# Low parts of the embedding projection weight moved from the vector engine to the Pool engine, in half-size pieces with rescaled semaphore counts

A Trainium2 kernel in raw Bass, reviewed for correctness before it was run.

## The reference

~~~python
import jax
import jax.numpy as jnp
from jax import lax
import numpy as np
D_MODEL = 1024
BATCH = 1
SEQ = 1024
DEPTH = 1
GRID_W = 64
N_MIXERS = 3
HEAD_DIM = 64
D_FF = 4 * D_MODEL
D_PLE = 256
NA_HEADS = D_MODEL // HEAD_DIM
NA_KH_MAX = 8
NA_KW = 16
GQA_HEADS = D_MODEL // HEAD_DIM
GQA_KV_HEADS = GQA_HEADS // 4
GQA_GROUP = GQA_HEADS // GQA_KV_HEADS
Q_BLOCK = 128
ROPE_THETA = 10000.0
ML_HEADS = 8
ML_DV = D_MODEL // ML_HEADS
ML_DQK = ML_DV // 2
ML_CHUNK = 64
N_A = (DEPTH + N_MIXERS - 1) // N_MIXERS
N_B = (DEPTH + N_MIXERS - 2) // N_MIXERS
N_C = DEPTH // N_MIXERS
DN_ALPHA = (2 * DEPTH) ** 0.25
DN_BETA = (8 * DEPTH) ** -0.25
EPS = 1e-6
kernel_name = 'hybrid_natten_gqa_mlstm_encoder'
def layer_norm(x, g, b):
    xf = x.astype(jnp.float32)
    mu = jnp.mean(xf, -1, keepdims=True)
    var = jnp.mean(jnp.square(xf - mu), -1, keepdims=True)
    return ((xf - mu) * lax.rsqrt(var + EPS) * g.astype(jnp.float32) + b.astype(jnp.float32)).astype(x.dtype)
def rms_norm(x, g):
    xf = x.astype(jnp.float32)
    return xf * lax.rsqrt(jnp.mean(jnp.square(xf), -1, keepdims=True) + EPS) * g.astype(jnp.float32)
def neighborhood_attention(x, w_qkv, rpb, w_o):
    bsz, seq, _ = x.shape
    rows = seq // GRID_W
    kh = min(NA_KH_MAX, rows)
    qkv = (x @ w_qkv).reshape(bsz, rows, GRID_W, 3, NA_HEADS, HEAD_DIM)
    q = qkv[:, :, :, 0] * HEAD_DIM ** -0.5
    k = qkv[:, :, :, 1]
    v = qkv[:, :, :, 2]
    col = np.arange(GRID_W)
    c0 = np.clip(col - NA_KW // 2, 0, GRID_W - NA_KW)
    col_in = (col[None, :] >= c0[:, None]) & (col[None, :] < c0[:, None] + NA_KW)
    dc = np.clip(col[None, :] - col[:, None], 1 - NA_KW, NA_KW - 1) + NA_KW - 1
    def row_block(r):
        r0 = jnp.clip(r - kh // 2, 0, rows - kh)
        q_r = lax.dynamic_index_in_dim(q, r, axis=1, keepdims=False)
        k_b = lax.dynamic_slice_in_dim(k, r0, kh, axis=1)
        v_b = lax.dynamic_slice_in_dim(v, r0, kh, axis=1)
        s = jnp.einsum('bqhd,bakhd->bhqak', q_r, k_b, preferred_element_type=jnp.float32)
        dr = r0 + jnp.arange(kh) - r + NA_KH_MAX - 1
        bias = rpb[:, dr[None, :, None], dc[:, None, :]].astype(jnp.float32)
        s = jnp.where(col_in[:, None, :], s + bias, -jnp.inf)
        pr = jax.nn.softmax(s, axis=(-2, -1))
        return jnp.einsum('bhqak,bakhd->bqhd', pr.astype(v.dtype), v_b)
    out = lax.map(row_block, jnp.arange(rows))
    return jnp.moveaxis(out, 0, 1).reshape(bsz, seq, D_MODEL) @ w_o
def axial_rope_tables(seq):
    t = jnp.arange(seq)
    row = (t // GRID_W).astype(jnp.float32)
    col = (t % GRID_W).astype(jnp.float32)
    n_pairs = HEAD_DIM // 4
    inv = ROPE_THETA ** (-jnp.arange(n_pairs, dtype=jnp.float32) / n_pairs)
    ang = jnp.concatenate([row[:, None] * inv, col[:, None] * inv], -1)
    return jnp.cos(ang), jnp.sin(ang)
def apply_rope(x, cos, sin):
    shape = (x.shape[1],) + (1,) * (x.ndim - 3) + (cos.shape[-1],)
    c = cos.reshape(shape)
    s = sin.reshape(shape)
    x0, x1 = x[..., 0::2], x[..., 1::2]
    return jnp.stack([x0 * c - x1 * s, x0 * s + x1 * c], -1).reshape(x.shape)
def gqa_axial(x, w_qkv, q_norm, k_norm, w_o):
    bsz, seq, _ = x.shape
    kvd = GQA_KV_HEADS * HEAD_DIM
    qkv = x @ w_qkv
    q = qkv[..., :D_MODEL].reshape(bsz, seq, GQA_KV_HEADS, GQA_GROUP, HEAD_DIM)
    k = qkv[..., D_MODEL:D_MODEL + kvd].reshape(bsz, seq, GQA_KV_HEADS, HEAD_DIM)
    v = qkv[..., D_MODEL + kvd:].reshape(bsz, seq, GQA_KV_HEADS, HEAD_DIM)
    cos, sin = axial_rope_tables(seq)
    q = (apply_rope(rms_norm(q, q_norm), cos, sin) * HEAD_DIM ** -0.5).astype(x.dtype)
    k = apply_rope(rms_norm(k, k_norm), cos, sin).astype(x.dtype)
    n_blk = seq // Q_BLOCK
    qb = jnp.moveaxis(q.reshape(bsz, n_blk, Q_BLOCK, GQA_KV_HEADS, GQA_GROUP, HEAD_DIM), 1, 0)
    def block(q_blk):
        s = jnp.einsum('bqkgd,bskd->bkgqs', q_blk, k, preferred_element_type=jnp.float32)
        pr = jax.nn.softmax(s, axis=-1)
        return jnp.einsum('bkgqs,bskd->bqkgd', pr.astype(v.dtype), v)
    out = lax.map(block, qb)
    return jnp.moveaxis(out, 0, 1).reshape(bsz, seq, D_MODEL) @ w_o
def mlstm_scan(q, k, v, log_i, log_f):
    bsz, nh, seq, dqk = q.shape
    dv = v.shape[-1]
    nc, L = seq // ML_CHUNK, ML_CHUNK
    qc, kc, vc = [jnp.moveaxis(a.reshape(bsz, nh, nc, L, a.shape[-1]), 2, 0) for a in (q, k, v)]
    ic, fc = [jnp.moveaxis(a.reshape(bsz, nh, nc, L), 2, 0) for a in (log_i, log_f)]
    tri = jnp.tril(jnp.ones((L, L), bool))
    def step(carry, xs):
        C, n, m = carry
        q_, k_, v_, li, lf = xs
        b = jnp.cumsum(lf, axis=-1)
        d = jnp.where(tri, b[..., :, None] - b[..., None, :] + li[..., None, :], -jnp.inf)
        inter = b + m[..., None]
        m_t = jnp.maximum(jnp.max(d, -1), inter)
        w = jnp.exp(d - m_t[..., None])
        s_inter = jnp.exp(inter - m_t)
        qk = jnp.einsum('bhtd,bhsd->bhts', q_, k_) * w
        num = s_inter[..., None] * jnp.einsum('bhtd,bhdv->bhtv', q_, C) + jnp.einsum('bhts,bhsv->bhtv', qk, v_)
        den = s_inter * jnp.einsum('bhtd,bhd->bht', q_, n) + jnp.sum(qk, -1)
        h = num / jnp.maximum(jnp.abs(den), jnp.exp(-m_t))[..., None]
        b_last = b[..., -1]
        g = b_last[..., None] - b + li
        m_new = jnp.maximum(b_last + m, jnp.max(g, -1))
        decay = jnp.exp(b_last + m - m_new)
        wk = jnp.exp(g - m_new[..., None])[..., None] * k_
        C_new = decay[..., None, None] * C + jnp.einsum('bhsd,bhsv->bhdv', wk, v_)
        n_new = decay[..., None] * n + jnp.sum(wk, -2)
        return (C_new, n_new, m_new), h
    init = (jnp.zeros((bsz, nh, dqk, dv), jnp.float32), jnp.zeros((bsz, nh, dqk), jnp.float32),
            jnp.zeros((bsz, nh), jnp.float32))
    _, h = lax.scan(step, init, (qc, kc, vc, ic, fc))
    return jnp.moveaxis(h, 0, 2).reshape(bsz, nh, seq, dv)
def mlstm_mixer(x, w_in, b_gates, norm_g, w_o):
    bsz, seq, _ = x.shape
    qk_w = ML_HEADS * ML_DQK
    z = x @ w_in
    def heads(a, dh):
        return a.reshape(bsz, seq, ML_HEADS, dh).transpose(0, 2, 1, 3).astype(jnp.float32)
    q = heads(z[..., :qk_w], ML_DQK) * ML_DQK ** -0.5
    k = heads(z[..., qk_w:2 * qk_w], ML_DQK)
    v = heads(z[..., 2 * qk_w:2 * qk_w + D_MODEL], ML_DV)
    o = jax.nn.sigmoid(z[..., 2 * qk_w + D_MODEL:2 * qk_w + 2 * D_MODEL].astype(jnp.float32))
    gates = (z[..., 2 * qk_w + 2 * D_MODEL:].astype(jnp.float32) + b_gates.astype(jnp.float32))
    gates = gates.reshape(bsz, seq, 4, ML_HEADS).transpose(2, 0, 3, 1)
    i_fw, f_fw, i_bw, f_bw = gates[0], gates[1], gates[2], gates[3]
    h_fw = mlstm_scan(q, k, v, i_fw, jax.nn.log_sigmoid(f_fw))
    flip = lambda a: jnp.flip(a, axis=2)
    h_bw = flip(mlstm_scan(flip(q), flip(k), flip(v), flip(i_bw), flip(jax.nn.log_sigmoid(f_bw))))
    h = (h_fw + h_bw).transpose(0, 2, 1, 3)
    h = rms_norm(h, norm_g.reshape(ML_HEADS, ML_DV)).reshape(bsz, seq, D_MODEL)
    return (o * h).astype(x.dtype) @ w_o
def setup_inputs(seed: int = 0) -> dict:
    key = jax.random.key(seed)
    ks = jax.random.split(key, 24)
    f32 = jnp.float32
    def dense(k, shape, scale=1.0):
        return jax.random.normal(k, shape, f32) * (shape[-2] ** -0.5) * scale
    def gain(k, shape):
        return 1.0 + 0.02 * jax.random.normal(k, shape, f32)
    def small(k, shape):
        return 0.02 * jax.random.normal(k, shape, f32)
    x = jax.random.normal(ks[0], (BATCH, SEQ, D_MODEL), f32)
    p = jax.random.normal(ks[1], (DEPTH, BATCH, SEQ, D_PLE), f32)
    na_scale = jnp.concatenate([jnp.ones((2 * D_MODEL,), f32), jnp.full((D_MODEL,), DN_BETA, f32)])
    na_w_qkv = dense(ks[2], (N_A, D_MODEL, 3 * D_MODEL)) * na_scale
    na_rpb = small(ks[3], (N_A, NA_HEADS, 2 * NA_KH_MAX - 1, 2 * NA_KW - 1))
    na_w_o = dense(ks[4], (N_A, D_MODEL, D_MODEL), DN_BETA)
    kvd = GQA_KV_HEADS * HEAD_DIM
    gq_scale = jnp.concatenate([jnp.ones((D_MODEL + kvd,), f32), jnp.full((kvd,), DN_BETA, f32)])
    gq_w_qkv = dense(ks[5], (N_B, D_MODEL, D_MODEL + 2 * kvd)) * gq_scale
    gq_q_norm = gain(ks[6], (N_B, HEAD_DIM))
    gq_k_norm = gain(ks[7], (N_B, HEAD_DIM))
    gq_w_o = dense(ks[8], (N_B, D_MODEL, D_MODEL), DN_BETA)
    ml_cols = 2 * ML_HEADS * ML_DQK + 2 * D_MODEL + 4 * ML_HEADS
    ml_w_in = dense(ks[9], (N_C, D_MODEL, ml_cols))
    f_bias = jnp.linspace(3.0, 6.0, ML_HEADS, dtype=f32)
    zero_b = jnp.zeros((ML_HEADS,), f32)
    ml_b_gates = (0.1 * jax.random.normal(ks[10], (N_C, 4, ML_HEADS), f32)
                  + jnp.stack([zero_b, f_bias, zero_b, f_bias])).reshape(N_C, 4 * ML_HEADS)
    ml_norm_g = gain(ks[11], (N_C, D_MODEL))
    ml_w_o = dense(ks[12], (N_C, D_MODEL, D_MODEL), DN_BETA)
    ln1_g = gain(ks[13], (DEPTH, D_MODEL))
    ln1_b = small(ks[14], (DEPTH, D_MODEL))
    w_ff1 = dense(ks[15], (DEPTH, D_MODEL, D_FF))
    w_ff2 = dense(ks[16], (DEPTH, D_FF, D_MODEL), DN_BETA)
    ln2_g = gain(ks[17], (DEPTH, D_MODEL))
    ln2_b = small(ks[18], (DEPTH, D_MODEL))
    w_ple_gate = dense(ks[19], (DEPTH, D_MODEL, D_MODEL))
    w_ple_proj = dense(ks[20], (DEPTH, D_PLE, D_MODEL), DN_BETA)
    return {'x': x, 'p': p, 'na_w_qkv': na_w_qkv, 'na_rpb': na_rpb, 'na_w_o': na_w_o,
            'gq_w_qkv': gq_w_qkv, 'gq_q_norm': gq_q_norm, 'gq_k_norm': gq_k_norm, 'gq_w_o': gq_w_o,
            'ml_w_in': ml_w_in, 'ml_b_gates': ml_b_gates, 'ml_norm_g': ml_norm_g, 'ml_w_o': ml_w_o,
            'ln1_g': ln1_g, 'ln1_b': ln1_b, 'w_ff1': w_ff1, 'w_ff2': w_ff2, 'ln2_g': ln2_g, 'ln2_b': ln2_b,
            'w_ple_gate': w_ple_gate, 'w_ple_proj': w_ple_proj}
def reference(x, p, na_w_qkv, na_rpb, na_w_o, gq_w_qkv, gq_q_norm, gq_k_norm, gq_w_o,
              ml_w_in, ml_b_gates, ml_norm_g, ml_w_o, ln1_g, ln1_b, w_ff1, w_ff2, ln2_g, ln2_b,
              w_ple_gate, w_ple_proj):
    for i in range(DEPTH):
        kind, j = i % N_MIXERS, i // N_MIXERS
        if kind == 0:
            mix = neighborhood_attention(x, na_w_qkv[j], na_rpb[j], na_w_o[j])
        elif kind == 1:
            mix = gqa_axial(x, gq_w_qkv[j], gq_q_norm[j], gq_k_norm[j], gq_w_o[j])
        else:
            mix = mlstm_mixer(x, ml_w_in[j], ml_b_gates[j], ml_norm_g[j], ml_w_o[j])
        x = layer_norm(DN_ALPHA * x + mix, ln1_g[i], ln1_b[i])
        hid = jnp.square(jax.nn.relu(x @ w_ff1[i]))
        ple = jax.nn.sigmoid(x @ w_ple_gate[i]) * (p[i] @ w_ple_proj[i])
        x = layer_norm(DN_ALPHA * x + hid @ w_ff2[i] + ple, ln2_g[i], ln2_b[i])
    return x
_drawn_inputs = setup_inputs
def setup_inputs(seed=0):
    import zlib
    import numpy as np
    out = dict(_drawn_inputs(seed))
    spreads = {}
    factors = {'na_rpb': 62.8, 'ln1_g': 2.682, 'ln1_b': 2.821, 'ln2_g': 8.236, 'ln2_b': 8.345}
    for name, (base, spread) in spreads.items():
        noise = np.random.default_rng([zlib.crc32(name.encode()), seed]).standard_normal(out[name].shape)
        drawn = base * np.exp(spread * noise) if base else spread * noise
        out[name] = jnp.asarray(drawn.astype(out[name].dtype))
    for name, factor in factors.items():
        out[name] = (out[name] * factor).astype(out[name].dtype)
    return out
~~~

## The kernel before

This version passed the check below.

Parts that the change does not touch are left out, as marked.

~~~python
from contextlib import ExitStack
import numpy as np
import concourse.bass as bass
from concourse import mybir
P = 128
D = 1024
T = 1024
HEAD = 64
HEADS = D // HEAD
PAIRS = HEADS // 2
GRID_W = 64
ROWS = T // GRID_W
KH, KW = 8, 16
GC = 8
GROUPS = T // P
KC = D // P
HALF = 512
DR, DC = 2 * KH - 1, 2 * KW - 1
NB = 3 * P
FF = 4 * D
PLE = 256
PC = PLE // P
ALPHA = float(2 ** 0.25)
EPS = 1e-6
MASKED = -1e38
F32 = mybir.dt.float32
F32R = mybir.dt.float32r
ALU = mybir.AluOpType
ACT = mybir.ActivationFunctionType
K_, Q_ = range(2)
W_COLUMN = {K_: D, Q_: 0}
V_COLUMN = 2 * D
PASSES = ((0, 0), (0, 1), (1, 0))
UNITS = 2 * GROUPS
TURN, LOW, WEIGH = 2, 3, 4
STEPS = PAIRS * UNITS + WEIGH + 1
GROUP_MMS = KC * len(PASSES)
PAIR_GROUPS = 4
FILL = PAIR_GROUPS * GROUP_MMS
STEP_FILL = FILL // UNITS
LAG = 2
AHEAD = FILL - LAG * STEP_FILL
V_HALVES = 2
V_TILES = V_HALVES * GROUPS
FIRST_TILES = 6
V_PLACES = 4
W_HIGHS, W_LOWS = 2, 4
HIGH_STEP = {K_: (13, 16), Q_: (5 + UNITS, 8 + UNITS)}
LOW_STEP = {K_: (14, 15, 17, 18), Q_: (6 + UNITS, 7 + UNITS, 9 + UNITS, 10 + UNITS)}
MASK_STEP, COPY_STEP = (11, 3), (12, 4)
PROJ_STEP, PROJ_LOW_STEP = (-2, -1), (-1, 1)
P_TURN_STEP = (0, 2, 6, 7)
EMBED_AT = {4: 1, 5: 2, 6: 1, 8: 2, 9: 2, 10: 1, 11: 2, 12: 1, 13: 2, 14: 1, 15: 1}
WO_HIGH_STEP = (4, 6, 8, 10, 12, 14, 16, 17)
WO_LOW_STEP = (6, 8, 10, 12, 14, 16, 17, 18)
WO_LOAD_STEP = {2: 4, 4: 5, 8: 6, 10: 7}
OUT_STORE_STEP, THIRD_WO_STEP = 3, 4
EARLY_SPLIT_STEP, EARLY_LOW_STEP = (13, 14), (14, 16)
EARLY_LOAD_STEP = (6, 7)
LN_LOAD_STEP = (11, 13)
EARLY_PRODUCTS = {16: 2, 17: 3, 18: 3, 19: 3, 20: 3}
EARLY_ORDER = [(0, 0), (1, 0), (0, 1), (1, 1)] + [(k, h) for k in range(2, KC) for h in range(2)]
LAST_SPLIT_STEP = 19
GATE_LOAD_TILE = (1, 1, 4, 5)
GATE_SPLIT_TILE = (2, 3, 5)
def blocks_of(g):
    return [d for d in (-1, 0, 1) if 0 <= g + d < GROUPS]
def runs_of(g):
    out = []
# ... lines 70 to 104 left out
def build_program(nc, x, p, w_qkv, rpb, w_o, ln1_g, ln1_b, w_ff1, w_ff2, ln2_g, ln2_b, w_gate, w_proj, mask, out):
    with ExitStack() as ctx:
        S = Shared()
        S.raw_at = aligned(nc.sbuf_base)
        S.raw = ctx.enter_context(nc.sbuf_tensor("weight_raw", [P, 4, D], F32))
        S.ident = ctx.enter_context(nc.sbuf_tensor("identity", [P, P], F32))
        S.act_at = aligned(nc.sbuf_base)
        S.act = [ctx.enter_context(nc.sbuf_tensor(f"act_T_{n}", [P, KC, T], F32R)) for n in ("hi", "lo")]
        S.free_at = aligned(nc.sbuf_base)
        KB = 1024
# ... lines 115 to 118 left out
        S.ps = [ctx.enter_context(nc.psum_tensor(f"bank{i}", [P, HALF], F32)) for i in range(8)]
        S.oT = nc.dram_tensor("attention_T", [PAIRS, P, T], F32).ap()
        S.v_parts = nc.dram_tensor("v_parts", [PAIRS, P, GROUPS, 2, 2, HEAD], F32)
        S.rpb_rows = nc.dram_tensor("rpb_rows", [GC, HEADS, DR, 3 * GC], F32).ap()
        S.rpb_stored = ctx.enter_context(nc.semaphore("rpb_rows_stored"))
        S.raw_in, S.wo_in, S.ff_in = ([ctx.enter_context(nc.semaphore(f"{n}_raw_in{i}")) for i in range(4)]
                                      for n in ("qkv", "w_o", "mlp"))
        S.x1 = nc.dram_tensor("x_after_attention", [GROUPS, P, D], F32).ap()
        S.x1T = nc.dram_tensor("x1_transposed", [2, 2, P, KC // 2, HALF], F32).ap()
        S.gated = nc.dram_tensor("gate", [GROUPS, P, D], F32).ap()
        S.embedded = nc.dram_tensor("ple_embedding", [GROUPS, P, D], F32).ap()
        S.y0 = nc.dram_tensor("residual_and_ple", [GROUPS, P, D], F32).ap()
        S.hid = nc.dram_tensor("hidden_combinations", [len(PRODUCTS), UNITS1, P, HALF], F32).ap()
        S.out_stored = ctx.enter_context(nc.semaphore("out_stored"))
        S.embed_stored = [ctx.enter_context(nc.semaphore(f"embed_stored{i}")) for i in range(3)]
        S.wo_hi, S.wo_lo = (ctx.enter_context(nc.semaphore(f"w_o_{n}_done")) for n in ("hi", "lo"))
        S.x1_stored = [ctx.enter_context(nc.semaphore(f"x1_stored{i}")) for i in range(2)]
# ... lines 136 to 138 left out
        S.x1T_stored = ctx.enter_context(nc.semaphore("x1_T_stored"))
        S.y_full, S.y_free, S.x1_ready, S.x1_turned, S.x1_copied, S.x1_lo, S.gate_hi, S.gate_lo = (
            ctx.enter_context(nc.semaphore(n)) for n in ("y_full", "y_free", "x1_ready", "x1_turned", "x1_T_copied",
                                                         "x1_T_lo_done", "gate_w_hi_done", "gate_w_lo_done"))
        S.block = ctx.enter_context(nc.Block())
        with ExitStack() as first:
            S.w_at = aligned(nc.sbuf_base)
            S.w = [first.enter_context(nc.sbuf_tensor(f"w_qkv_{n}", [P, 2, KC, P], F32R)) for n in ("hi", "lo")]
            S.w_hi, S.w_lo = (first.enter_context(nc.semaphore(f"w_{n}_done")) for n in ("hi", "lo"))
# ... lines 148 to 154 left out
LAST = PAIRS - 1
LN_STEPS = 6
BLOCK_CHUNKS = 4
def load_rows(sp, S, slot, a, row, rows=1, cols=D, column=0):
    width = a.shape[-1]
    src = bass.AP(a.tensor, a.offset + row * width + column, [[width, P], [P * width, rows], [1, cols]])
    return sp.dma_start(S.raw[:, slot, :].rearrange("p (k n) -> p k n", k=rows), src)
def load_gate(sp, S, w_gate, i):
    load_rows(sp, S, 2 + i % 2, w_gate, 2 * i * P, 2, HALF, 0).then_inc(S.ff_in[2 + i % 2], 16)
def gate_high(nc, act, S, i):
    act.wait_ge(S.ff_in[2 + i % 2], 16 * (1 + i // 2))
    nc.scalar.activation(S.gate_w[0][i][:, :], S.raw[:, 2 + i % 2, :], ACT.Copy).then_inc(S.gate_hi, 1)
def gate_low(nc, eng, engine_of, S, i):
    eng.wait_ge(S.gate_hi, i + 1)
    engine_of.tensor_tensor(S.gate_w[1][i][:, :], S.raw[:, 2 + i % 2, :], S.gate_w[0][i][:, :].bitcast(F32),
                            ALU.subtract).then_inc(S.gate_lo, 1)
def x1_T_tile(S, t, q):
    return S.ps[4 + 2 * (t % 2) + q]
# ... lines 173 to 198 left out
def x1_low(nc, dve, S, t):
    for q in range(2):
        if x1_has_parts(t, q):
            dve.wait_ge(S.x1_copied, x1_copies(t, q))
            nc.vector.tensor_tensor(S.act[1][:, 4 * q:4 * q + 4, t * P:(t + 1) * P],
                                    x1_T_tile(S, t, q)[:, :].rearrange("p (i t) -> p i t", i=4),
                                    S.act[0][:, 4 * q:4 * q + 4, t * P:(t + 1) * P].bitcast(F32),
                                    ALU.subtract).then_inc(S.x1_lo, 1)
def store_whole(sp, S, t):
    for q in range(2):
# ... lines 209 to 235 left out
def attention(nc, S, x, w_qkv, rpb, mask, w_o, p, w_proj, ln_g, ln_b, w_gate):
    with ExitStack() as ctx:
        def sb(name, shape, dt=F32):
            return ctx.enter_context(nc.sbuf_tensor(name, shape, dt))
        def sem(name):
            return ctx.enter_context(nc.semaphore(name))
# ... lines 242 to 331 left out
        KB = 1024
# ... lines 333 to 348 left out
        TILES = [(t, t % 2, t // 2) for t in range(GROUPS)]
# ... lines 350 to 353 left out
        WARM = (4, 4)
        TAIL = 2
# ... lines 356 to 363 left out
        V_STORED = 16 * (V_TILES // V_PLACES)
        V_LOADED = 16 * (PAIRS // 2)
# ... lines 366 to 379 left out
        Q_SCALE = HEAD ** -0.5
# ... lines 381 to 395 left out
        def _(sp):
            def load_w(kind, offset):
                sp.dma_start(S.raw[:, kind + 1, :].rearrange("p (k n) -> p k n", k=KC),
                             qkv_chunk(w_qkv, kind, offset)).then_inc(S.raw_in[kind], 16)
            def load_bias(h, jn):
# ... lines 401 to 419 left out
            def store_v(n):
                c, g = divmod(n, GROUPS)
                row = 2 * 2 * HEAD
                sp.wait_ge(v_lo, n + 1)
# ... lines 424 to 479 left out
            def load_p(th):
                for i in range(4):
                    sp.dma_start(S.raw[:, 2 + th, i * PLE:(i + 1) * PLE], token_tile(p, 4 * th + i)).then_inc(ple_in[2 + th], 16)
            def store_out(j):
                sp.wait_ge(out_done, 4 * j + (4 + 2))
                sp.dma_start(bass.AP(S.oT.tensor, j * P * T, [[T, P], [1, T]]), o_st[:, :]).then_inc(out_stored, 16)
            for j in range(LAST):
                if j + 2 < PAIRS:
                    next_w(K_, j + 2)
                if j == LAST - 1:
                    load_p(1)
                    for k in range(PC):
                        if k:
                            sp.wait_ge(w_lo, low_count(K_, LAST))
                        load_rows(sp, S, k, w_proj, k * P).then_inc(ple_in[k], 16)
                if j:
                    load_bias(1, j + 1)
                    store_out(j - 1)
                sp.wait_ge(pv_done, UNITS * j + 3)
                load_v(1 - j % 2, j + 1)
                if j + 2 < PAIRS:
                    next_w(Q_, j + 2)
                if j == LAST - 1:
                    sp.wait_ge(w_lo, low_count(Q_, LAST))
                    load_p(0)
                k_twice(1 - j % 2, j + 1)
                if j + 2 < PAIRS:
                    load_bias(0, j + 2)
            def load_wo(n):
                load_rows(sp, S, n % 4, w_o, n * P).then_inc(S.wo_in[n % 4], 16)
            for n in range(PC):
                sp.wait_ge(proj_w_lo, n + 1)
                load_wo(n)
            sp.wait_ge(p_turned, 2)
            load_wo(2)
            for u in range(2 * GROUPS):
                t, half = divmod(u, 2)
                if u in LN_LOAD_STEP:
                    place, a = ((gain, ln_g), (shift, ln_b))[LN_LOAD_STEP.index(u)]
                    sp.wait_ge(proj_full, PAIR_GROUPS * PAIRS)
                    src = bass.AP(a.tensor, a.offset, [[0, P], [P, KC], [1, P]])
                    sp.dma_start(place, src).then_inc(ln_in, 16)
                if u in EARLY_LOAD_STEP:
                    i = EARLY_LOAD_STEP.index(u)
                    sp.wait_ge(out_stored, 16 * PAIRS)
                    sp.dma_start(early_raw(i)[:, 0:LAST, :], bass.AP(S.oT.tensor, i * P, [[T, P], [P * T, LAST], [1, P]]))\
                      .then_inc(early_in[i], 16)
                if u in WO_LOAD_STEP:
                    n = WO_LOAD_STEP[u]
                    sp.wait_ge(wo_lo, n - 3)
# ... lines 530 to 585 left out
            for each in TILES:
                tile(*each)
        @block.gpsimd
        def _(pool):
            nc.gpsimd.memset(S.ident[:, :], 0.0).then_inc(ident_step, 1)
            pool.wait_ge(ident_step, 1)
            nc.gpsimd.affine_select(out=S.ident[:, :], in_=S.ident[:, :], compare_op=ALU.not_equal, fill=1.0,
                                    base=0, pattern=[[-1, P]], channel_multiplier=1).then_inc(ident_step, 1)
            nc.gpsimd.memset(bias_in[:, :, :, :], MASKED).then_inc(ident_step, 1)
            def split(kind, jn, i):
                part = slice(i * KC // W_LOWS, (i + 1) * KC // W_LOWS)
                pool.wait_ge(w_hi, high_count(kind, jn, i * W_HIGHS // W_LOWS + 1))
                nc.gpsimd.tensor_tensor(
                    w[1][:, kind, part, :], S.raw[:, kind + 1, :].rearrange("p (k n) -> p k n", k=KC)[:, part, :],
                    w[0][:, kind, part, :].bitcast(F32), ALU.subtract).then_inc(w_lo, 1)
            def normalise(j, u):
                n = P * len(blocks_of(u % GROUPS))
                pool.wait_ge(recip_done, UNITS * j + (u + 1))
                nc.gpsimd.tensor_tensor(prob[:, u % 4, 0:n], prob[:, u % 4, 0:n],
                                        recip[:, u % 4:u % 4 + 1].to_broadcast([P, n]), ALU.mult).then_inc(prob_ready, 1)
            def bias_parts(h):
# ... lines 607 to 609 left out
            def mask_bias(h, loads):
                pool.wait_ge(bias_loaded[h], loads)
                src, table, inner, _ = bias_parts(h)
                nc.gpsimd.tensor_tensor(inner, src, table, ALU.add)
            def copy_bias(h):
                src, _, _, full = bias_parts(h)
                nc.gpsimd.tensor_copy(full, src).then_inc(bias_ready, 1)
            for k in range(KC):
                pool.wait_ge(w_hi, k + 1)
                nc.gpsimd.tensor_tensor(w_v[1][1][:, k, :], v_raw(k), w_v[0][1][:, k, :].bitcast(F32),
                                        ALU.subtract).then_inc(w_lo, 1)
            for kind in (K_, Q_):
                for i in range(W_LOWS):
                    split(kind, 0, i)
            pool.wait_ge(mask_loaded, 16)
            for h in range(2):
                mask_bias(h, 16 * ROWS)
                copy_bias(h)
            for g in range(-UNITS, 0):
                for piece in pieces_at(LOW_STEP, g):
                    split(*piece)
            def wo_high(n, half):
                cols = slice(half * HALF, (half + 1) * HALF)
                if half == 0:
                    if n == 0:
                        pool.wait_ge(proj_full, PAIR_GROUPS * PAIRS)
                    elif n == 2:
                        pool.wait_ge(score_full, UNITS * LAST)
                    elif n == 5:
                        pool.wait_ge(pv_done, UNITS * LAST + 3)
                    elif n == 6:
                        pool.wait_ge(score_full, UNITS * PAIRS)
                    pool.wait_ge(S.wo_in[n % 4], 16 * (n // 4 + 1))
                copied = nc.gpsimd.tensor_copy(wo(0, n)[:, cols], S.raw[:, n % 4, cols])
                if half:
                    copied.then_inc(wo_hi, 1)
            for g in range(STEPS):
                j, s = divmod(g, UNITS)
                last = g - UNITS * LAST
                if g < PAIRS * UNITS:
                    normalise(j, s)
                for piece in pieces_at(LOW_STEP, g):
                    split(*piece)
                for h in range(2):
                    jn = j + 1 - h
                    if not 0 < jn < PAIRS:
                        continue
                    if s == MASK_STEP[h]:
                        pool.wait_ge(score_done, UNITS * (jn - 1) + (GROUPS * (h + 1) + 2))
                        mask_bias(h, 16 * ROWS * (jn + 1))
                    if s == COPY_STEP[h]:
                        copy_bias(h)
                for half in range(2):
                    if last - half in WO_HIGH_STEP:
                        wo_high(WO_HIGH_STEP.index(last - half), half)
            def tile(t, par, nth):
                if t >= 2:
                    pool.wait_ge(o_hi, t + 1)
                    nc.gpsimd.tensor_tensor(o_part[1][:, par, :, :], o_raw[:, par, :, :],
                                            o_part[0][:, par, :, :].bitcast(F32), ALU.subtract).then_inc(o_lo, 1)
                if t - 2 in GATE_SPLIT_TILE:
                    gate_low(nc, pool, nc.gpsimd, S, GATE_SPLIT_TILE.index(t - 2))
            for each in TILES:
                tile(*each)
        @block.scalar
        def _(act):
            def split(kind, jn, i):
                part = slice(i * KC // W_HIGHS, (i + 1) * KC // W_HIGHS)
                act.wait_ge(S.raw_in[kind], 16 * jn + 16)
                if jn:
                    act.wait_ge(proj_full, PAIR_GROUPS * (jn - 1) + 2 * (kind + 1))
                nc.scalar.activation(w[0][:, kind, part, :],
                                     S.raw[:, kind + 1, :].rearrange("p (k n) -> p k n", k=KC)[:, part, :],
                                     ACT.Copy).then_inc(w_hi, 1)
            def evac(jn, gi, h):
# ... lines 685 to 704 left out
            def turned_tile(j, u):
# ... lines 706 to 708 left out
                for first, count in runs_of(g):
                    at = first - blocks_of(g)[0]
                    last = nc.scalar.activation(pT_part(pT[0], g, first, count),
                                                tile_ps[u % 2][:, at * P:(at + count) * P].rearrange(
                                                    "p (b q) -> p b q", b=count), ACT.Copy)
                last.then_inc(turned_hi, 1)
            def softmax_exp(j, u):
                g = u % GROUPS
# ... lines 717 to 725 left out
            def proj_work(s):
                if s in PROJ_STEP:
                    k = PROJ_STEP.index(s)
                    act.wait_ge(proj_full, PAIR_GROUPS * PAIRS - 1)
                    act.wait_ge(ple_in[k], V_STORED + 16)
                    nc.scalar.activation(S.act[0][:, 2 * k:2 * k + 2, 0:HALF],
                                         S.raw[:, k, :].rearrange("p (h n) -> p h n", h=2), ACT.Copy).then_inc(proj_w_hi, 1)
                for n in p_turns_at(s):
                    act.wait_ge(p_turned, n + 1)
# ... lines 735 to 742 left out
            def last_pair_work(s):
                if s in EARLY_SPLIT_STEP:
                    t = EARLY_SPLIT_STEP.index(s)
                    act.wait_ge(early_in[t], V_LOADED + 16)
                    nc.scalar.activation(early_part(0, t)[:, 0:LAST, :], early_raw(t)[:, 0:LAST, :], ACT.Copy)\
# ... lines 748 to 779 left out
            for g in range(STEPS):
                j, s = divmod(g, UNITS)
                last = g - UNITS * LAST
                for u in embeds_at(last - 1):
                    embedded(u)
# ... lines 785 to 793 left out
                for piece in pieces_at(HIGH_STEP, g):
                    split(*piece)
                proj_work(last)
                last_pair_work(last)
            def split(t, par, nth):
                act.wait_ge(o_in[par], 16 * (nth + 1))
                act.wait_ge(y_full, 2 * t + 2)
                nc.scalar.activation(o_part[0][:, par, :, :], o_raw[:, par, :, :], ACT.Copy).then_inc(o_hi, 1)
            def tile(t, par, nth):
                if t < GROUPS - 2:
                    split(t + 2, par, nth + 1)
                if t in GATE_SPLIT_TILE:
                    i = GATE_SPLIT_TILE.index(t)
                    if i == 0:
                        for n in range(3):
# ... lines 809 to 821 left out
        def _(dve):
            def evac(jn, gi, h):
# ... lines 824 to 827 left out
                if kind == Q_:
                    low = nc.vector.scalar_tensor_tensor(out=q_st[other, par, h, cols], in0=src, scalar=Q_SCALE,
                                                         in1=q_st[own, par, h, cols].bitcast(F32), op0=ALU.mult,
                                                         op1=ALU.subtract)
                else:
                    low = nc.vector.tensor_tensor(k_st[1][own, par, h, cols], src, k_st[0][own, par, h, cols].bitcast(F32),
                                                  ALU.subtract)
                low.then_inc(proj_free, 1)
            def first_split(k):
                dve.wait_ge(first_hi, k + 1)
                nc.vector.tensor_tensor(w_v[1][0][:, k, :], v_raw(k), w_v[0][0][:, k, :].bitcast(F32),
                                        ALU.subtract).then_inc(first_lo, 1)
            def v_low(n):
                dve.wait_ge(v_hi, n + 1)
                parts = v_place[n % V_PLACES]
                nc.vector.tensor_tensor(parts[:, :, 1, :], v_bank(n).rearrange("p (e d) -> p e d", d=HEAD),
                                        parts[:, :, 0, :].bitcast(F32), ALU.subtract).then_inc(v_lo, 1)
            def first_copy():
                dve.wait_ge(x_turned, 2)
                nc.vector.tensor_copy(x_dest(0, 0, 1), x_chunk_T(1)).then_inc(first_step, 1)
            def x_low(k, t):
# ... lines 849 to 852 left out
                nc.vector.tensor_tensor(x_dest(1, k, t), x_chunk_T(t), x_dest(0, k, t).bitcast(F32),
                                        ALU.subtract).then_inc(x_lo, 1)
            def turned_tile(j, u):
                dve.wait_ge(turned_hi, UNITS * j + (u + 1))
                g = u % GROUPS
                for first, count in runs_of(g):
                    at = first - blocks_of(g)[0]
                    last = nc.vector.tensor_tensor(
                        pT_part(pT[1], g, first, count),
                        tile_ps[u % 2][:, at * P:(at + count) * P].rearrange("p (b q) -> p b q", b=count),
                        pT_part(pT[0], g, first, count).bitcast(F32), ALU.subtract)
                last.then_inc(turned_lo, 1)
            def add_bias(j, u):
                h, g = u // GROUPS, u % GROUPS
# ... lines 867 to 895 left out
                x_low(k, 1)
                first_split(k)
            for k in range(2, KC):
                first_split(k)
                x_low(k, 0)
                x_low(k, 1)
            for n in range(V_TILES):
                v_low(n)
            for g in range(-UNITS, 0):
                for which in evacs_at(g):
                    evac(*which)
            def early_low(t):
                dve.wait_ge(early_hi, t + 1)
                nc.vector.tensor_tensor(early_part(1, t)[:, 0:LAST, :], early_raw(t)[:, 0:LAST, :],
                                        early_part(0, t)[:, 0:LAST, :].bitcast(F32), ALU.subtract).then_inc(early_lo, 1)
            def wo_low(n):
                dve.wait_ge(wo_hi, n + 1)
                nc.vector.tensor_tensor(wo(1, n), S.raw[:, n % 4, :], wo(0, n).bitcast(F32), ALU.subtract).then_inc(wo_lo, 1)
            def proj_low(k):
                dve.wait_ge(proj_w_hi, k + 1)
                nc.vector.tensor_tensor(S.act[1][:, 2 * k:2 * k + 2, 0:HALF], S.raw[:, k, :].rearrange("p (h n) -> p h n", h=2),
                                        S.act[0][:, 2 * k:2 * k + 2, 0:HALF].bitcast(F32), ALU.subtract).then_inc(proj_w_lo, 1)
            def p_low(n):
                dve.wait_ge(p_hi, n + 1)
                nc.vector.tensor_tensor(pT_place(1, n), p_bank(n)[:, :], pT_place(0, n).bitcast(F32),
                                        ALU.subtract).then_inc(p_lo, 1)
            def last_low():
                for t in range(2):
                    dve.wait_ge(o_hi, t + 1)
                    nc.vector.tensor_tensor(early_part(1, t)[:, LAST, :], o_st[:, t * P:(t + 1) * P],
                                            early_part(0, t)[:, LAST, :].bitcast(F32), ALU.subtract).then_inc(o_lo, 1)
            for g in range(STEPS):
                j, s = divmod(g, UNITS)
                last = g - UNITS * LAST
                if g < PAIRS * UNITS:
                    add_bias(j, s)
                if 0 <= g - LOW < PAIRS * UNITS:
                    turned_tile(*divmod(g - LOW, UNITS))
                if last - 1 == LAST_SPLIT_STEP:
                    last_low()
                for jo, so in pairs_at(g - 1):
                    for h, b in out_low_at(jo, so):
                        out_sum(jo, h, b)
                if g:
                    for which in evacs_at(g - 1):
                        evac(*which)
                if last in PROJ_LOW_STEP:
                    proj_low(PROJ_LOW_STEP.index(last))
                for n in p_turns_at(last - 1):
                    p_low(n)
                if last in EARLY_LOW_STEP:
                    early_low(EARLY_LOW_STEP.index(last))
                if last in WO_LOW_STEP:
                    wo_low(WO_LOW_STEP.index(last))
                if g < PAIRS * UNITS:
                    invert_total(j, s)
            dve.wait_ge(ln_in, 16 + 32)
            def tile(t, par, nth):
                row = x1[:, par, :]
                dve.wait_ge(tile_x_in[par], 16 * nth + 16)
                dve.wait_ge(x1_stored[par], 16 * nth + 16)
                for h in range(2):
                    cols = slice(h * HALF, (h + 1) * HALF)
                    dve.wait_ge(y_full, 2 * t + (h + 1 + 4))
                    nc.vector.scalar_tensor_tensor(out=row[:, cols], in0=xin[:, par, cols], scalar=ALPHA,
                                                   in1=S.ps[2 * par + h][:, :], op0=ALU.mult, op1=ALU.add)\
# ... lines 962 to 972 left out
        def _(pe):
            def project(first, last):
                for m in range(first, last):
                    jn, gi, i = m // FILL, m % FILL // GROUP_MMS, m % GROUP_MMS
                    kind, t = gi // 2, gi % 2
# ... lines 978 to 1003 left out
            def v_products(n, k, passes=(0, 1, 2)):
                c, g = divmod(n, GROUPS)
                for i in passes:
                    wp, ap = PASSES[i]
# ... lines 1008 to 1070 left out
                            stop=(part == 1 and k == (4 if b == 0 else 7)), skip_group_check=True)
                mm.then_inc(pv_done, 1)
            def turn_p_rows(n):
                c, th = n % 2, n // 2
                pe.wait_ge(ple_in[2 + th], V_STORED + 64)
                if n == 0:
                    pe.wait_ge(proj_free, 2 * PAIR_GROUPS * PAIRS + 2)
                elif n == 1:
                    pe.wait_ge(p_lo, 1)
                else:
                    pe.wait_ge(embed_out, n + 1)
                for i in range(4):
                    mm = nc.tensor.transpose(p_bank(n)[:, i * P:(i + 1) * P],
                                             S.raw[:, 2 + th, i * PLE + c * P:i * PLE + (c + 1) * P], S.ident[:, :])
                mm.then_inc(p_turned, 1)
            def embed(u):
                t, half = divmod(u, 2)
                if u == 0:
                    pe.wait_ge(proj_w_lo, PC)
                    pe.wait_ge(p_lo, 2)
                elif u == 1:
                    pe.wait_ge(proj_free, 2 * PAIR_GROUPS * PAIRS + 4)
                elif u in (4, 5):
                    pe.wait_ge(p_lo, u - 1)
                else:
                    pe.wait_ge(embed_out, u - 1)
                for k in range(PC):
                    for n, (wp, ap) in enumerate(PASSES):
                        mm = nc.tensor.matmul(embed_bank(u)[:, :],
                                              pT_place(ap, 2 * (t // 4) + k)[:, (t % 4) * P:(t % 4 + 1) * P],
                                              proj_part(wp, k, half), start=(k == 0 and n == 0), stop=(k == PC - 1 and n == 2))
                mm.then_inc(embed_full, 1)
            def out_products(t, par, k, h, tile):
                for n, (wp, ap) in enumerate(PASSES):
                    mm = nc.tensor.matmul(S.ps[2 * par + h][:, :], tile(ap, k), wo(wp, k)[:, h * HALF:(h + 1) * HALF],
                                          start=(k == 0 and n == 0), stop=(k == KC - 1 and n == 2), skip_group_check=True)
                if k == KC - 1:
                    mm.then_inc(y_full, 1)
            def early_products(t, first, last):
                for k, h in EARLY_ORDER[first:last]:
                    if k == 0 and h == 0:
                        pe.wait_ge(early_lo, t + 1)
# ... lines 1113 to 1152 left out
            for g in range(STEPS):
                j, s = divmod(g, UNITS)
                last = g - UNITS * LAST
                if g < PAIRS * UNITS:
                    scores(j % 2, j, s)
                if 0 <= g - TURN < PAIRS * UNITS:
                    turn_p(*divmod(g - TURN, UNITS))
                for jo, so in pairs_at(g):
                    for h, k in pv_units_at(so):
                        weigh_v(jo % 2, jo, jo // 2, h, k)
                project(min(AHEAD + STEP_FILL * g, PAIRS * FILL), min(AHEAD + STEP_FILL * (g + 1), PAIRS * FILL))
                for u in embeds_at(last):
                    embed(u)
                for n in p_turns_at(last):
                    turn_p_rows(n)
                if last in EARLY_PRODUCTS:
                    done = sum(EARLY_PRODUCTS[i] for i in EARLY_PRODUCTS if i < last)
                    early_products(0, done, done + EARLY_PRODUCTS[last])
            early_products(1, 0, 6)
            early_products(0, 2 * LAST, 2 * KC)
# ... lines 1173 to 1190 left out
UNIT = 2 * P
UNITS1 = FF // UNIT
CUBE_UNITS = 4
CUBES = UNITS1 // CUBE_UNITS
PAIR_TILES = GROUPS // 2
LN2_STEPS = 3 * PAIR_TILES + 1
GATE_PRODUCTS = (1, 2, 5, 3, 6, 7, 4)
W1_PLACES = 12
PIECE_UNIT = [n - 1 for n in range(2 * GROUPS)]
UNIT_STEPS = (1, 4, 5, 6, 2, 7, 3)
PREP = (1, 5, 6, 2, 7, 4, 3)
PRODUCTS = (1, 2, 5, 3, 6, 7, 4)
STEPS2 = len(PRODUCTS) * CUBES
LAST_FROM = STEPS2 - CUBES
CHAIN = {1: 0, 2: 0, 5: 1, 3: 1, 6: 2, 7: 2, 4: 2}
CONTINUES = (2, 3, 7, 4)
FIRST_STEP = {p: CUBES * i for i, p in enumerate(PRODUCTS)}
A11, A12, A21, A22, HS1, HS2, HS3, HS4 = range(8)
STAGED = {1: A11, 2: A12, 5: HS1, 3: HS4, 6: HS2, 7: HS3, 4: A22}
B_BLOCKS = {1: (A11,), 2: (A21,), 5: (A12, A11), 3: (A22,), 6: (A22, A21), 7: (A22, A12), 4: ()}
B_LOADS = [(n, q) for n in range(LAST_FROM) for q in B_BLOCKS[PRODUCTS[n // CUBES]]]
B_SUMS = [(5, 0), (5, 1), (5, 2), (5, 3), (6, 0), (6, 1), (4, 0), (6, 2), (4, 1), (6, 3), (4, 2), (7, 0), (4, 3),
          (7, 1), (7, 2), (7, 3)]
LAST_PARTS = (1, 2, 0, 3)
LAST_COLUMNS = (slice(0, HALF // 2), slice(HALF // 2, HALF))
def token_columns(a, g, cols):
    return bass.AP(a.tensor, a.offset + g * GC * D + cols.start, [[GRID_W * D, ROWS], [D, GC], [1, cols.stop - cols.start]])
def mlp(nc, S, w_ff1, w_ff2, ln_g, ln_b, w_gate, out):
    with ExitStack() as ctx:
        def at(name, shape, offset, dt=F32):
            return nc.alloc_sbuf_tensor_at(name, shape, dt, offset=offset)
        def sem(name):
            return ctx.enter_context(nc.semaphore(name))
        KB = 1024
# ... lines 1225 to 1316 left out
        GATE_PIECES = 2 * GROUPS
        G21_IN, G22_IN, G11_IN, G12_IN = (S.ff_in[0], 16), (S.ff_in[1], 16), (S.ff_in[2], 48), (S.ff_in[3], 48)
        X11_IN, X12_IN, X22_IN, X21_IN = (S.wo_in[0], 48), (S.wo_in[1], 48), (S.wo_in[2], 64), (S.wo_in[3], 48)
        BLOCK_ORDER = (A11, A22, A21, A12)
        SUM_ORDER = (HS1, HS3, HS2, HS4)
        EVACUATION_ORDER = (5, 6, 7, 3, 4)
# ... lines 1323 to 1404 left out
        LAST_UNIT = UNITS1 - 1
        ADDED_STEPS = [CUBES * (i + 1) - 1 for i in range(1, len(PRODUCTS) - 1)]
        MERGE_ORDER = (A22, A12, A21)
        STORE_COLUMNS = (slice(0, HALF), slice(HALF, HALF + HALF // 2), slice(HALF + HALF // 2, D))
        OUT_ORDER = (0, 1, 2, 4, 3, 5, 6, 7)
# ... lines 1410 to 1796 left out
        def _(dve):
            nc.vector.memset(eps[:, :], EPS)
            def x_low(i, t):
                cols = slice(t * P, (t + 1) * P)
                dve.wait_ge(xc_hi, PAIR_TILES * i + t + 1)
                nc.vector.tensor_tensor(xc[i][:, 1, :, cols], x_raw[i][:, :, cols], xc[i][:, 0, :, cols].bitcast(F32),
                                        ALU.subtract).then_inc(xc_lo, 1)
            def gate_operand_low(n, source):
                dve.wait_ge(S.gate_hi, n + 3)
                nc.vector.tensor_tensor(wg[n % 2][:, 1, :, :], source, wg[n % 2][:, 0, :, :].bitcast(F32),
                                        ALU.subtract).then_inc(S.gate_lo, 1)
            def w1_low(u, i):
                p = PREP[i]
                dve.wait_ge(s_hi, 7 * u + i + 1)
                nc.vector.tensor_tensor(w1_part(1, u, p), w1_source(u, p), w1_part(0, u, p).bitcast(F32),
                                        ALU.subtract).then_inc(s_lo, 1)
            def w2_low(n):
                dve.wait_ge(t2_hi, n + 1)
                nc.vector.tensor_tensor(w2_buffer(1, n), w2_source(n), w2_buffer(0, n).bitcast(F32),
                                        ALU.subtract).then_inc(t2_lo, 1)
            def last_low(b):
                dve.wait_ge(last_hi, LAST_PARTS.index(b) + 1)
                nc.vector.tensor_tensor(last_part(1, b), b_sum[:, b, :, :], last_part(0, b).bitcast(F32),
                                        ALU.subtract).then_inc(last_lo, 1)
            def hid_low(n, t):
                dve.wait_ge(s2_hi, prepared(n, t))
                nc.vector.tensor_tensor(hid_part(1, n, t), hid_source(n, t), hid_part(0, n, t).bitcast(F32),
                                        ALU.subtract).then_inc(s2_lo, 1)
            def sub(dst, a, b, count):
                nc.vector.tensor_tensor(dst, a, b, ALU.subtract).then_inc(count, 1)
            def sums_1_3(u):
                dve.wait_ge(raw_in[u % 2], 16 * (u // 2 + 1))
# ... lines 1829 to 2164 left out
            LAST_TILE = GROUPS - 1
# ... lines 2166 to 2186 left out
        def _(pe):
            def gate_product(n, t):
# ... lines 2189 to 2207 left out
                else:
                    pe.wait_ge(xc_lo, PAIR_TILES * (5, 6, 7, 4).index(p) + t + 1)
                if n >= 2 and t == 0:
                    pe.wait_ge(S.gate_lo, n + 3)
# ... lines 2212 to 2233 left out
            def unit_product(u, p):
# ... lines 2235 to 2261 left out
                else:
                    bank = bank_c(u)
                    pe.wait_ge(evacuated, evacuations(u + 1, 5))
                pe.wait_ge(s_lo, 7 * u + PREP.index(p) + 1)
                for k in range(KH4):
                    for n, (wp, ap) in enumerate(PASSES):
# ... lines 2268 to 2308 left out
            for t in range(PAIR_TILES):
                n = LAST_FROM + t
                free_bank(4, t)
                for b in range(CUBES):
                    pe.wait_ge(last_lo, LAST_PARTS.index(b) + 1)
                    pe.wait_ge(s2_lo, prepared(n, b))
                    if t < PAIR_TILES - 1 or b < CUBES - 1:
# ... lines 2316 to 2320 left out
INPUTS = ["x", "p", "na_w_qkv", "na_rpb", "na_w_o", "ln1_g", "ln1_b", "w_ff1", "w_ff2", "ln2_g", "ln2_b",
# ... lines 2322 to 2327 left out
def kernel(**inputs):
# ... lines 2329 to 2333 left out
    args = [nc.dram_tensor(name, a.shape, mybir.dt.from_np(a.dtype), kind="ExternalInput").ap()
            for name, a in arrays.items()]
    shape = inputs["x"].shape
    args.append(nc.dram_tensor("out", shape, F32, kind="ExternalOutput").ap())
# ... lines 2338 to 2341 left out
~~~

## The change

The kernel splits fp32 operands into a high and a low float32r part and multiplies the parts in three passes. The low part of the embedding projection weight was computed by the vector engine in two instructions around the start of the last head pair, where that engine is already loaded. The change gives this subtraction to the Pool engine as four 512-column pieces, one per step at last = -1, 0, 1, 2. `proj_w_lo` now counts half chunks, so the waits that free the raw slots and start the embedding products are doubled.

~~~diff
--- before.py
+++ after.py
@@ -47,9 +47,9 @@
 W_HIGHS, W_LOWS = 2, 4
 HIGH_STEP = {K_: (13, 16), Q_: (5 + UNITS, 8 + UNITS)}
 LOW_STEP = {K_: (14, 15, 17, 18), Q_: (6 + UNITS, 7 + UNITS, 9 + UNITS, 10 + UNITS)}
 MASK_STEP, COPY_STEP = (11, 3), (12, 4)
-PROJ_STEP, PROJ_LOW_STEP = (-2, -1), (-1, 1)
+PROJ_STEP, PROJ_LOW_STEP = (-2, -1), (-1, 0, 1, 2)
 P_TURN_STEP = (0, 2, 6, 7)
 EMBED_AT = {4: 1, 5: 2, 6: 1, 8: 2, 9: 2, 10: 1, 11: 2, 12: 1, 13: 2, 14: 1, 15: 1}
 WO_HIGH_STEP = (4, 6, 8, 10, 12, 14, 16, 17)
 WO_LOW_STEP = (6, 8, 10, 12, 14, 16, 17, 18)
@@ -507,9 +507,9 @@
                     load_bias(0, j + 2)
             def load_wo(n):
                 load_rows(sp, S, n % 4, w_o, n * P).then_inc(S.wo_in[n % 4], 16)
             for n in range(PC):
-                sp.wait_ge(proj_w_lo, n + 1)
+                sp.wait_ge(proj_w_lo, 2 * (n + 1))
                 load_wo(n)
             sp.wait_ge(p_turned, 2)
             load_wo(2)
             for u in range(2 * GROUPS):
@@ -627,8 +627,12 @@
                 copy_bias(h)
             for g in range(-UNITS, 0):
                 for piece in pieces_at(LOW_STEP, g):
                     split(*piece)
+            def proj_low(k, half):
+                pool.wait_ge(proj_w_hi, k + 1)
+                nc.gpsimd.tensor_tensor(S.act[1][:, 2 * k + half, 0:HALF], S.raw[:, k, half * HALF:(half + 1) * HALF],
+                                        S.act[0][:, 2 * k + half, 0:HALF].bitcast(F32), ALU.subtract).then_inc(proj_w_lo, 1)
             def wo_high(n, half):
                 cols = slice(half * HALF, (half + 1) * HALF)
                 if half == 0:
                     if n == 0:
@@ -658,8 +662,10 @@
                         pool.wait_ge(score_done, UNITS * (jn - 1) + (GROUPS * (h + 1) + 2))
                         mask_bias(h, 16 * ROWS * (jn + 1))
                     if s == COPY_STEP[h]:
                         copy_bias(h)
+                if last in PROJ_LOW_STEP:
+                    proj_low(*divmod(PROJ_LOW_STEP.index(last), 2))
                 for half in range(2):
                     if last - half in WO_HIGH_STEP:
                         wo_high(WO_HIGH_STEP.index(last - half), half)
             def tile(t, par, nth):
@@ -910,12 +916,8 @@
                                         early_part(0, t)[:, 0:LAST, :].bitcast(F32), ALU.subtract).then_inc(early_lo, 1)
             def wo_low(n):
                 dve.wait_ge(wo_hi, n + 1)
                 nc.vector.tensor_tensor(wo(1, n), S.raw[:, n % 4, :], wo(0, n).bitcast(F32), ALU.subtract).then_inc(wo_lo, 1)
-            def proj_low(k):
-                dve.wait_ge(proj_w_hi, k + 1)
-                nc.vector.tensor_tensor(S.act[1][:, 2 * k:2 * k + 2, 0:HALF], S.raw[:, k, :].rearrange("p (h n) -> p h n", h=2),
-                                        S.act[0][:, 2 * k:2 * k + 2, 0:HALF].bitcast(F32), ALU.subtract).then_inc(proj_w_lo, 1)
             def p_low(n):
                 dve.wait_ge(p_hi, n + 1)
                 nc.vector.tensor_tensor(pT_place(1, n), p_bank(n)[:, :], pT_place(0, n).bitcast(F32),
                                         ALU.subtract).then_inc(p_lo, 1)
@@ -938,10 +940,8 @@
                         out_sum(jo, h, b)
                 if g:
                     for which in evacs_at(g - 1):
                         evac(*which)
-                if last in PROJ_LOW_STEP:
-                    proj_low(PROJ_LOW_STEP.index(last))
                 for n in p_turns_at(last - 1):
                     p_low(n)
                 if last in EARLY_LOW_STEP:
                     early_low(EARLY_LOW_STEP.index(last))
@@ -1085,9 +1085,9 @@
                 mm.then_inc(p_turned, 1)
             def embed(u):
                 t, half = divmod(u, 2)
                 if u == 0:
-                    pe.wait_ge(proj_w_lo, PC)
+                    pe.wait_ge(proj_w_lo, 2 * PC)
                     pe.wait_ge(p_lo, 2)
                 elif u == 1:
                     pe.wait_ge(proj_free, 2 * PAIR_GROUPS * PAIRS + 4)
                 elif u in (4, 5):
~~~

## The check

The check is the build for the chip, then a run in the instruction-level simulator with its race detector on. The run must end, and the outputs must be finite and agree with the reference within bounds. The ways it can end:

A. it passes
B. a data race: two accesses to the same memory (SBUF, PSUM or DRAM) that nothing orders, a PSUM bank conflict among them
C. a semaphore race: a wait that different increments can meet, or an increment or clear that is not ordered with a wait and can change what the wait sees
D. deadlock or hang: instructions wait on each other for ever, whether the build finds the cycle, the simulator stops, or the run times out
E. NaN or inf turns up in an output or on the way
F. wrong values: finite, but they differ from the reference by more than the check allows
G. a read of memory that was never written or still holds another tile's data, or an access out of bounds
H. the build refuses the kernel: no space, an operand or instruction that the hardware rules do not allow, or a check of the builder such as low-precision accumulation
I. the chip stops the program with an error

## The review, before the run

**Counts on `proj_w_lo`.** The only increments shown now come from Pool, one per call of `proj_low(k, half)`. `PROJ_LOW_STEP` is `(-1, 0, 1, 2)`, and `divmod(PROJ_LOW_STEP.index(last), 2)` gives (0,0), (0,1), (1,0), (1,1). Each value of `last` occurs once in the `g` loop, so the total is 4.
- SP waits `2 * (n + 1)`: 2 before slot 0 is reloaded and 4 before slot 1. Both halves of a chunk have then been read.
- PE waits `2 * PC` = 4 in `embed(0)`.
- All increments come from one engine in program order, so no wait can be met by the wrong one.
- The old vector-engine definition and call are both removed.

**Overwriting `S.act[1][:, 0:4, 0:HALF]`.** This held the low part of x in token columns 0 to 511, which PE reads.
- Pool waits `proj_w_hi >= k + 1`. The scalar engine raises that only after `act.wait_ge(proj_full, PAIR_GROUPS * PAIRS - 1)`, which is 31.
- The one group left is Q with t = 1, which reads columns 512 and up.
- The chain from PE through the scalar engine to Pool orders the write. It also covers the original `x_low` write, which PE had waited for.

**Reads by Pool.** `S.act[0]` is written by the activation that raises `proj_w_hi`. `S.raw[:, k, :]` arrived by a DMA that the scalar engine waited for through `ple_in[k]`, so it is covered transitively. The next writer of the raw slot is `load_wo(n)`, behind the doubled wait. Later reuse of the hi and lo places has to follow the embedding products, and those follow `proj_w_lo >= 4`.

**What the vector engine loses.** It no longer waits on `proj_w_hi`, so anything that leaned silently on that wait could break.
- `p_low` waits `p_hi`, `early_low` waits `early_hi`, `wo_low` waits `wo_hi` and `last_low` waits `o_hi`.
- The evacuation, bias and output sums run the same code for earlier pairs, where no `proj_low` existed.
- No visible instruction depends on the removed wait.

**Deadlock.** LAST begins at g = 112.
- PE finishes projection group 31 when 84 + 6(g+1) reaches 744, at g = 109.
- The scalar engine makes the high parts at g = 110 and 111. Pool waits for them at g = 111 and 113.
- The scalar engine's turned tiles reach back to Pool's normalise two steps earlier, so no edge points forward.
- SP loads both projection chunks at the start of its j = 6 pass. The second needs `w_lo` for the K weights of pair 7, which Pool finishes at about g = 98.
- SP now blocks until Pool's g = 114. The bias, V and K transfers that Pool steps up to 114 need are issued before `load_wo(0)`.
- Pool waits on `wo_in` only from last = 4.
- `embed(0)` sits at PE's last = 4, after scores 0 to 4 were issued, so Pool's last = 2 can be reached.

**Shapes and dtypes.** All three operands are [128, 512]. Output chunk `2 * k + half` matches columns `half * HALF` onward, the same layout as the old `"p (h n) -> p h n"` form. Pool already writes float32r low parts with a bitcast high operand in `split`. No PSUM operand is involved, which the Trainium skill's "GPSIMD Engine Reference" would forbid.

**Pool against itself.** That page also warns that consecutive Pool instructions do not synchronise the cores. These pieces read nothing Pool has just written and stay in the same partitions, so the warning does not bite.

**Numerics.** The same fp32 subtraction is made, so the values do not change.

**Least trust.** A wait on `proj_w_lo` in the omitted lines, still holding an old count, would be too weak. Some semaphores do seem to be shared with offsets (`ple_in` at `V_STORED + 16`, `ln_in` at `16 + 32`). The visible waits on `proj_w_lo` start from zero, which points to a semaphore of its own, and the change is said to leave the omitted parts untouched.

Chances: A 92%, B 3%, C 1%, D 2%, E 0.3%, F 0.7%, G 0.3%, H 0.5%, I 0.2%.

Forecast: A.

## The result

The version passed the check. It also gave the right result on a Trainium2 chip.

## Which parts matter

Each of these was run through the same check:

- the change without its part at lines 511 to 511 (from `sp.wait_ge(proj_w_lo, n + 1)`) of the kernel before: failed with a data race ("RaceCondition: Single-core race (core 0) / READ(weight_raw) without proper synchronization with prior op WRITE(weight_raw) that updates w_o_raw_in0 to 16, but this READ only waited on w_o_raw_in0 >= 0. The prior op is SDMA packets on HWDGE queue of SP (qSPDynamicHW) engines 0,1,2,3,4,5,6,7,8,9,10,11,12,13,14,15 (#378 on engine 0). / Prior Instruction I-583 :  SP DMACopy wait:S[w_proj_lo_done]>=1 out=[dt.float32@weight_raw_set:[[4096, 128], [1, 1024]]] in=[dt.float32@in_na_w_o_set:[[1024, 128], [1, 1024]]] queue=qSPDynamicHW mode=Copy oob_is_err=True cce_")
- the change without its part at lines 914 to 917 (from `def proj_low(k):`) of the kernel before: passed the check

## Why

**The count and the two slots.** Pool raises `proj_w_lo` once per half chunk, four times in all. `PROJ_LOW_STEP` is `(-1, 0, 1, 2)`. `divmod(PROJ_LOW_STEP.index(last), 2)` turns that into (0,0), (0,1), (1,0), (1,1), one piece in each of four successive trips of the `g` loop.

Chunk `k` is therefore fully read when the count reaches `2 * (k + 1)`. That is the number in `sp.wait_ge(proj_w_lo, 2 * (n + 1))`, ahead of `load_wo(n)`, which overwrites raw slot `n`.

**What the slip does.** The run with the old wait, `sp.wait_ge(proj_w_lo, n + 1)`, failed with a data race. The tool names the earlier write as an SP DMA waiting for `S[w_proj_lo_done]>=1`, with the `w_o` input as its source. It reports a read of `weight_raw` that waited only on `w_o_raw_in0 >= 0`.

That DMA is `load_wo(0)`, released after piece (0,0). Piece (0,1) still has to read `S.raw[:, 0, HALF:2 * HALF]` and waits on nothing that follows the DMA. The message, which is cut short as printed, does not show the reading instruction. That it is Pool's second half follows from the code.

By the same count, slot 1 could be released at 2, before any piece of chunk 1 had run. The tool reported slot 0, and slot 1 was not run separately.

**The start of the products.** PE reads all four pieces in `embed`. The wait is `pe.wait_ge(proj_w_lo, 2 * PC)`, which is 4. Left at `PC`, it would ask for the two pieces of chunk 0 alone, and no wait printed for `embed(0)` would by itself order PE's reads of `S.act[1][:, 2:4, 0:HALF]` after Pool's writes. Whether PE's earlier waits in left-out lines, such as those of `turn_p`, would order them is not shown. This was not run.

**The place being overwritten.** `S.act[1][:, 0:4, 0:HALF]` held part of the transposed x. Pool waits on `proj_w_hi`. The scalar engine raises it after `act.wait_ge(proj_full, PAIR_GROUPS * PAIRS - 1)`, which is 31. The group still open has `gi` 3, so `kind` is `Q_` and `t` is 1, the second half of the token columns. Pool writes only the first 512 columns.

**No cycle.** Group 31 ends at product 744. PE's bound `84 + 6 * (g + 1)` reaches that at g = 109, where `last` is -3. In code order the scalar engine makes the high parts at `last` -2 and -1. Pool consumes them at -1 through 2, and PE starts `embed(0)` at `last` = 4. Pool's own wait on the `w_o` loads first appears in `wo_high` at `last` = 4. Each of these waits points back to earlier work, and the passing run agrees.

**The deleted function.** With the old vector-engine `proj_low` definition left in, the version still passed. Its only call had gone, so the definition emitted nothing. Deleting it is tidying. Keeping the old call was not run; indices 2 and 3 would then have named chunks that do not exist.

**Not settled.** No run dropped the vector engine's former wait alone, so the harmlessness of dropping it rests on reading the visible code and on the passing run. Whether the move saves time is not shown.

## On a chip

The version gave the right result on a Trainium2 chip, so that run is not open here. The Trainium skill's "GPSIMD Engine Reference" warns that consecutive Pool instructions are not a barrier between the cores, but by the code each piece reads what the scalar engine and a DMA wrote, and stays in its own partitions. One chip run does not show how the weaker wait would have behaved there.

## The review in hindsight

The forecast was right. The deciding step was the count on `proj_w_lo`: four increments, SP waiting for 2 and then 4, so that "Both halves of a chunk have then been read." The run with the old wait confirms that this number is what protects slot 0.

The review named as least trusted an omitted wait on `proj_w_lo` that still held an old count. The passing run shows no sign of one, and the tool's name `w_proj_lo_done` fits the guess of a semaphore of its own.

One thing was left out, which the forecast did not need. The review showed the doubled wait to be sufficient but did not work out what the single count would have released. That would have shown that slot 1 was exposed as a whole and slot 0 by half. The figure "about g = 98" also rests on `pieces_at`, whose body is left out, and was given without that mark; it does not affect the conclusion.

## What to carry to other kernels

When one instruction is cut into several that raise the same semaphore, find each wait on it, rescale it to the count at which the last piece it depends on is done, and check that the pieces finish in the order counted. Check the waits that free a source buffer for reload as well as those that start a consumer: here the old count on the reload wait alone was a data race. When work moves to another engine, confirm that the old engine's call is gone, and check what else leaned on the waits it made; here a leftover definition that nothing called changed nothing.
